# A change to a kernel

A Trainium2 kernel in raw Bass. Each change is traced through the code before it is run; then its result is given, and at the end why.

## The inputs

From the reference program:

~~~python
D_MODEL = 1024
BATCH = 1
SEQ = 256
DEPTH = 2
DEC_BATCH = 8
DEC_SEQ = 8
PAST_LEN = 2048
PAGE_SIZE = 128
MIX_WIDTH = D_MODEL
SGU_HEADS = 4
SGU_WIDTH = MIX_WIDTH // 2
SGU_HEAD_DIM = SGU_WIDTH // SGU_HEADS
CHUNK = 128
POOL_WINDOWS = (2, 4, 8, 16)
POOL_GROUPS = len(POOL_WINDOWS)
POOL_WIDTH = MIX_WIDTH - SGU_WIDTH
POOL_GROUP_DIM = POOL_WIDTH // POOL_GROUPS
POOL_BUF = max(POOL_WINDOWS) - 1
IN_WIDTH = 2 * SGU_WIDTH + POOL_WIDTH
D_FF = 7 * D_MODEL // 2
N_EXPERTS = 8
TOP_K = 2
N_DENSE = (DEPTH + 1) // 2
N_MOE = DEPTH // 2
EPS = 1e-6
kernel_name = 'hybrid_sgu_pool_adaln_decoder_step'
_drawn_inputs = setup_inputs
def setup_inputs(seed: int = 0) -> dict:
    key = jax.random.key(seed)
    ks = jax.random.split(key, 32)
    f32 = jnp.float32
    nrm = lambda k, shape, s: jax.random.normal(k, shape, f32) * s
    gain = lambda k, shape: 1.0 + nrm(k, shape, 0.02)
    return {
        'x_prompt': nrm(ks[0], (BATCH, SEQ, D_MODEL), 1.0),
        'x_sample': nrm(ks[1], (DEC_BATCH, DEC_SEQ, D_MODEL), 1.0),
        'state_pool': nrm(ks[2], (DEPTH, DEC_BATCH, POOL_BUF, POOL_WIDTH), 1.0),
        'c_prompt': nrm(ks[3], (BATCH, D_MODEL), 1.0),
        'c_sample': nrm(ks[4], (DEC_BATCH, D_MODEL), 1.0),
        'norm1_g': gain(ks[5], (DEPTH, D_MODEL)),
        'norm2_g': gain(ks[6], (DEPTH, D_MODEL)),
        'ada_w': nrm(ks[7], (DEPTH, D_MODEL, 6 * D_MODEL), 0.5 * D_MODEL ** -0.5),
        'ada_b': nrm(ks[8], (DEPTH, 6 * D_MODEL), 0.02),
        'w_in': nrm(ks[9], (DEPTH, D_MODEL, IN_WIDTH), D_MODEL ** -0.5),
        'v_norm_g': gain(ks[10], (DEPTH, SGU_WIDTH)),
        'v_norm_b': nrm(ks[11], (DEPTH, SGU_WIDTH), 0.02),
        'sgu_w': nrm(ks[12], (DEPTH, SGU_HEADS, CHUNK, CHUNK), CHUNK ** -0.5),
        'sgu_b': 1.0 + nrm(ks[13], (DEPTH, SGU_HEADS, CHUNK), 0.1),
        'pool_w': nrm(ks[14], (DEPTH, POOL_GROUPS, POOL_GROUP_DIM, POOL_GROUP_DIM), POOL_GROUP_DIM ** -0.5),
        'pool_scale': 1.0 + nrm(ks[15], (DEPTH, POOL_WIDTH), 0.1),
        'branch_a_g': gain(ks[16], (DEPTH, SGU_WIDTH)),
        'branch_b_g': gain(ks[17], (DEPTH, POOL_WIDTH)),
        'w_out': nrm(ks[18], (DEPTH, MIX_WIDTH, D_MODEL), MIX_WIDTH ** -0.5),
        'ffn_w1': nrm(ks[19], (N_DENSE, D_MODEL, D_FF), D_MODEL ** -0.5),
        'ffn_w3': nrm(ks[20], (N_DENSE, D_MODEL, D_FF), D_MODEL ** -0.5),
        'ffn_w2': nrm(ks[21], (N_DENSE, D_FF, D_MODEL), D_FF ** -0.5),
        'router_w': nrm(ks[22], (N_MOE, D_MODEL, N_EXPERTS), D_MODEL ** -0.5),
        'moe_w1': nrm(ks[23], (N_MOE, N_EXPERTS, D_MODEL, D_FF), D_MODEL ** -0.5),
        'moe_w3': nrm(ks[24], (N_MOE, N_EXPERTS, D_MODEL, D_FF), D_MODEL ** -0.5),
        'moe_w2': nrm(ks[25], (N_MOE, N_EXPERTS, D_FF, D_MODEL), D_FF ** -0.5),
        'final_g': gain(ks[26], (D_MODEL,)),
    }
def setup_inputs(seed=0):
    import zlib
    import numpy as np
    out = dict(_drawn_inputs(seed))
    spreads = {}
    factors = {'norm2_g': 3.449,
     'v_norm_g': 2.907,
     'v_norm_b': 2.82,
     'branch_a_g': 6.145,
     'branch_b_g': 6.316,
     'final_g': 2.777}
    for name, (base, spread) in spreads.items():
        noise = np.random.default_rng([zlib.crc32(name.encode()), seed]).standard_normal(out[name].shape)
        drawn = base * np.exp(spread * noise) if base else spread * noise
        out[name] = __import__('jax').numpy.asarray(drawn.astype(out[name].dtype))
    for name, factor in factors.items():
        out[name] = (out[name] * factor).astype(out[name].dtype)
    return out
~~~

## The kernel

This version passes the check below. Parts that the changes do not touch are left out, as marked.

~~~python
from contextlib import ExitStack
import numpy as np
import concourse.bass as bass
import concourse.mybir as mybir
F32 = mybir.dt.float32
F32R = mybir.dt.float32r
I32 = mybir.dt.int32
U32 = mybir.dt.uint32
ALU = mybir.AluOpType
ACT = mybir.ActivationFunctionType
AX = mybir.AxisListType
P = 128
D = 1024
KD = D // P
DEPTH = 2
NP_TOK = 256
NSEQ = 8
TS = 8
NS_TOK = NSEQ * TS
T = NP_TOK + NS_TOK
VBLK = (0, P, T - P)
BLK = [P, P, NS_TOK]
NBLK = len(BLK)
ROWS = 1 + NSEQ
# ... lines 25 to 29 left out
HALF = 512
# ... lines 31 to 41 left out
RAW = 6
SPL = 3
EXTRA_MAX = 4
NI = E + EXTRA_MAX
AHEAD = 2
# ... lines 47 to 69 stand in the diff
for part in PARTS:
    if part[0] == "ada":
        for _ in range(part[1]):
            KIND.append((True, n_plain))
            n_plain += 1
    else:
        START.setdefault(part[0:2], len(KIND))
        START_S.setdefault(part[0:2], n_split)
        for _ in range(part[2]):
            KIND.append((False, n_split))
            n_split += 1
U_OF_PLAIN = [u for u, (plain, _) in enumerate(KIND) if plain]
U_OF_SPLIT = [u for u, (plain, _) in enumerate(KIND) if not plain]
U_MOE, S_MOE = len(KIND), n_split
# ... lines 84 to 87 left out
def build_program(nc):
    shapes = {
        'x_prompt': (1, NP_TOK, D), 'x_sample': (NSEQ, TS, D), 'state_pool': (DEPTH, NSEQ, BUF, HALF),
        'c_prompt': (1, D), 'c_sample': (NSEQ, D), 'norm1_g': (DEPTH, D), 'norm2_g': (DEPTH, D),
        'ada_w': (DEPTH, D, 6 * D), 'ada_b': (DEPTH, 6 * D), 'w_in': (DEPTH, D, 3 * HALF),
        'v_norm_g': (DEPTH, HALF), 'v_norm_b': (DEPTH, HALF), 'sgu_w': (DEPTH, H, P, P), 'sgu_b': (DEPTH, H, P),
        'pool_w': (DEPTH, H, P, P), 'pool_scale': (DEPTH, HALF), 'branch_a_g': (DEPTH, HALF),
        'branch_b_g': (DEPTH, HALF), 'w_out': (DEPTH, D, D), 'ffn_w1': (1, D, DFF), 'ffn_w3': (1, D, DFF),
# ... lines 96 to 98 left out
    out_shapes = [(1, NP_TOK, D), (NSEQ, TS, D), (DEPTH, 1, BUF, HALF), (DEPTH, NSEQ, BUF, HALF),
                  (DEPTH, 1, P, HALF), (DEPTH, NSEQ, TS, HALF)]
# ... lines 101 to 103 left out
    d['mod_rows'] = nc.dram_tensor("mod_rows", (3, KD * ROWS, P), F32, kind="Internal").ap()
    d['item_rows'] = nc.dram_tensor("item_rows", (NI * P, D), F32, kind="Internal").ap()
    o = [nc.dram_tensor(f"out_{i}", s, F32, kind="ExternalOutput").ap() for i, s in enumerate(out_shapes)]
    with ExitStack() as ctx:
        write_program(nc, ctx, d, o)
def write_program(nc, ctx, d, o):
    def sb(name, shape, dt=F32):
        return ctx.enter_context(nc.sbuf_tensor(name, shape, dt))
    def sem(name):
        return ctx.enter_context(nc.semaphore(name))
# ... lines 114 to 117 left out
    raw = sb("raw", [P, RAW, KB, B])
# ... lines 119 to 137 left out
    (h_hi, h_lo, g_hi, g_lo), (xs_hi, xs_lo, gt_hi, gt_lo, gt2_hi, gt2_lo, slot_sel, scale_row, shift_row) = views(
        "split", F32R,
        [(KD, T), (KD, T), (KB, T), (KB, T)],
        [(KD, P), (KD, P), (KB, P), (KB, P), (KB, P), (KB, P), (D,), (D,), (D,)])
    scale_row, shift_row = scale_row.bitcast(F32), shift_row.bitcast(F32)
# ... lines 143 to 155 left out
    ident = sb("ident", [P, P])
# ... lines 157 to 160 left out
    (vng, vnb, pw, gw, gs), (x_tok,) = views(
        "mix", F32, [(HALF,), (HALF,), (H, P), (DEPTH, H, P), (DEPTH, H, NS_TOK)], [(NBLK, D)])
# ... lines 163 to 226 left out
    gt2p = sp_[:].rearrange("p l a b c -> p (l a b c)")[:, 0:D]
# ... lines 228 to 230 left out
    mrow = gt2s[:, 0:3 * P].rearrange("p (j c) -> p j c", c=P)
    scale_s, shift_s = e_y[0:NS_TOK], pp[:].rearrange("p a b -> p (a b)")[0:NS_TOK, 0:D]
    mod_cols = [gain[:, 1, 1].rearrange("p k r -> p (k r)"),
# ... lines 234 to 243 left out
    ps = ctx.enter_context(nc.psum_tensor("ps", [P, 8, 512], F32))
    raw_in = [sem(f"raw_in{i}") for i in range(RAW)]
# ... lines 246 to 248 left out
    plain_used = sem("plain_used")
# ... lines 250 to 260 left out
    half_in = [sem(f"half_in{i}") for i in range(RAW)]
# ... lines 262 to 269 left out
    mod_add = sem("mod_add")
# ... lines 271 to 310 left out
    xtok_cp = sem("xtok_cp")
    gain_ready = sem("gain_ready")
    rows_tr = sem("rows_tr")
# ... lines 314 to 319 stand in the diff
    oh0_ready = sem("oh0_ready")
    tok_rec = sem("tok_rec")
    xg_scaled = sem("xg_scaled")
# ... lines 323 to 325 left out
    xg_done = sem("xg_done")
# ... lines 327 to 386 left out
    def _(sp):
        def load(u, src, dst=None):
            if u >= RAW:
                plain, n = KIND[u - RAW]
                sp.wait_ge(plain_used if plain else lo_ready, n + 1)
            sp.dma_start(raw[:, u % RAW] if dst is None else dst, src).then_inc(raw_in[u % RAW], 16)
        def load_ada(g, i0, i1):
            l, part, _ = GROUPS[g]
            for i in range(i0, i1):
                u = U_OF_PLAIN[GROUP_AT[g] + i]
                if g <= FIRST_B:
                    half = [d['ada_w'][l][P * k:P * (k + 1), 0:GROUP_COLS].rearrange("p (c h n) -> p c h n", c=2, h=2)[:, :, g, :]
                            for k in (2 * i, 2 * i + 1)]
                    load(u, half[0], raw[:, u % RAW, 0:2])
                    sp.dma_start(raw[:, u % RAW, 2:4], half[1]).then_inc(half_in[u % RAW], 16)
                elif g in CHUNK:
                    load(u, d['ada_w'][l][2 * P * i:2 * P * (i + 1), D * CHUNK[g]:D * (CHUNK[g] + 1)].rearrange(
                        "(q p) n -> p q n", p=P), raw[:, u % RAW].rearrange("p (q c) n -> p q (c n)", q=2))
                else:
                    load(u, d['ada_w'][l][P * i:P * (i + 1), GROUP_COLS * part:GROUP_COLS * (part + 1)],
                         raw[:, u % RAW].rearrange("p k n -> p (k n)"))
# ... lines 408 to 412 left out
        def load_first_mixer():
            load_ada(FIRST_A, 0, 4)
            load_in(0, 0)
            load_in(0, 1)
            load_ada(FIRST_B, 0, 4)
            load_in(0, 2)
            load_in(0, 3)
            load_ada(SELF_A[0], 0, 4)
            load_in(0, 4)
            load_ada(SELF_A[0], 4, 8)
            load_in(0, 5)
            load_ada(SELF_B[0], 0, 4)
            for j in range(N_OUT):
                load_out(0, j)
        def load_next_mixer():
            load_in(1, 0)
            load_ada(SELF_A[1], 0, 6)
            load_in(1, 1)
# ... lines 431 to 439 stand in the diff
            sp.dma_start(xtok[:, b, :], d['x_prompt'][0, b * P:(b + 1) * P, :]).then_inc(x_in, 16)
        sp.dma_start(xtok[0:NS_TOK, 2, :], d['x_sample'].rearrange("b t d -> (b t) d")).then_inc(x_in, 16)
        load_first_mixer()
        w = (d['ffn_w1'][0], d['ffn_w3'][0], d['ffn_w2'][0])
        for j, src in enumerate(step_units(*w, 0)):
            if j == 2:
                load_ada(GATE2, 0, 4)
                load_ada(NEXT, 0, 6)
            if j == 3:
                load_ada(NEXT, 6, 8)
            load(U_OF_SPLIT[S_FFN + j], src)
        sp.wait_ge(plain_used, GROUP_AT[NEXT + 1])
        sp.wait_ge(lo_ready, S_FFN + 3)
        with sp.Fori(1, NSTEP) as s:
            for j, src in enumerate(dyn_units(*w, s)):
                sp.wait_ge(lo_ready, s * 6 + (S_FFN + 4 - 6 + j - RAW + 1))
                slot = (U_FFN + 4 + j) % RAW
                sp.dma_start(raw[:, slot], src).then_inc(raw_in[slot], 16)
        for j, src in enumerate(step_units(*w, NSTEP)):
            load(U_FFN + 4 + 6 * (NSTEP - 1) + j, src)
        load_next_mixer()
        def load_item(i, e, j0=0, j1=N_FFN):
# ... lines 462 to 467 stand in the diff
            for j, src in enumerate(step_units(*w, 0)):
                if j0 <= j < j1:
                    put(j, src)
            if j1 < N_FFN:
                return
            with sp.Fori(1, NSTEP) as s:
                for j, src in enumerate(dyn_units(*w, s)):
# ... lines 475 to 494 stand in the diff
        n_items = sp.value_load(table[0:1, EXTRA_MAX:EXTRA_MAX + 1], min_val=E, max_val=E + EXTRA_MAX)
        with sp.If(n_items > E):
            with sp.Fori(E, n_items) as i:
                ex = sp.value_load(table[0:1, bass.ds(i - E, 1)], min_val=0, max_val=E - 1)
                load_item(i, ex)
            sp.nop()
        for b in range(NBLK):
            n = BLK[b]
            sp.wait_ge(y_done, b + 1)
            dst = o[0][0, b * P:(b + 1) * P, :] if b < 2 else o[1].rearrange("b t d -> (b t) d")
            sp.dma_start(dst, y1[b][0:n]).then_inc(y_stored, 16)
        sp.wait_ge(y_stored, 16 * NBLK)
        sp.wait_ge(stored, 16 * DEPTH * 3)
        sp.wait_ge(v_stored, 16 * DEPTH * 2)
    @block.gpsimd
    def _(gp):
# ... lines 511 to 515 left out
        def load_layer(l):
            gp.dma_start(pw[:], d['pool_w'][l].rearrange("g c e -> c g e")).then_inc(layer_in, 16)
            gp.dma_start(g_bias[:].rearrange("p h t -> p (h t)"),
                         d['sgu_b'][l].rearrange("h t -> (h t)").partition_broadcast(P)).then_inc(layer_in, 16)
            gp.dma_start(vng[:], d['v_norm_g'][l].partition_broadcast(P)).then_inc(layer_in, 16)
            gp.dma_start(vnb[:], d['v_norm_b'][l].partition_broadcast(P)).then_inc(layer_in, 16)
        g = nc.gpsimd
        g.memset(cT[:], 0.0).then_inc(c_zero, 1)
        step(g.memset(ident[:], 0.0))
        step(g.affine_select(out=ident[:], in_=ident[:], compare_op=ALU.not_equal, fill=1.0, base=0,
# ... lines 526 to 547 left out
        for b in range(NSEQ):
            for l in range(DEPTH):
                gp.dma_start(gs_raw[b * TS:(b + 1) * TS, l * H:(l + 1) * H, NS_TOK + b * TS:NS_TOK + (b + 1) * TS],
                             d['sgu_w'][l, :, 0:TS, 0:TS].rearrange("h t s -> t h s")).then_inc(aux_in, 16)
        gp.wait_ge(plain_used, GROUP_AT[FIRST_B + 1])
        gp.dma_start(buf_raw[0:NSEQ * BUF], d['state_pool'].rearrange("l b r c -> (b r) l c")).then_inc(buf_in, 16)
        load_layer(0)
        gp.wait_ge(prep_cp, 4)
        for l in range(DEPTH):
# ... lines 557 to 566 left out
            if l == 0:
                for j in range(DEPTH):
                    gp.dma_start(o[3][j, :, 0:BUF - TS, :], d['state_pool'][j, :, TS:BUF, :]).then_inc(stored, 16)
# ... lines 570 to 572 left out
                g.affine_select(out=gs[:], in_=gs[:], compare_op=ALU.is_ge, fill=0.0, base=P - NS_TOK,
                                pattern=[[0, DEPTH * H], [1, NS_TOK]], channel_multiplier=-1).then_inc(masked, 1)
# ... lines 575 to 579 left out
            gp.dma_start(o[5][l].rearrange("b t c -> (b t) c"), v_norm[NS_TOK:P, 2, :]).then_inc(v_stored, 16)
            gp.wait_ge(st_cp, l + 1)
            gp.dma_start(o[2][l, 0], pst[NS_TOK:NS_TOK + BUF]).then_inc(stored, 16)
            gp.dma_start(o[3][l, :, BUF - TS:, :], pst[0:NS_TOK]).then_inc(stored, 16)
# ... lines 584 to 592 left out
        for k in range(0, KD, 2):
            gp.wait_ge(x_new, 2 * KD // 2 + k // 2 + 1)
            g.tensor_tensor(xs_scaled[:, k:k + 2, :].rearrange("p k (b t) -> p k b t", t=TS),
                            x[:, k:k + 2, NP_TOK:T].rearrange("p k (b t) -> p k b t", t=TS),
                            gain[:, 1, 1, k:k + 2, 1:ROWS].unsqueeze(3).to_broadcast([P, 2, NSEQ, TS]),
# ... lines 598 to 610 left out
        for b in range(NBLK):
            n = BLK[b]
            gp.wait_ge(tok_cp, NBLK + b + 1)
            gp.dma_start(d['tok_rows'][b * P:b * P + n, :], htok[0:n, b, :]).then_inc(tok_out, 16)
        gp.dma_start(fgain, d['final_g'].partition_broadcast(P)).then_inc(fg_in, 16)
# ... lines 616 to 621 left out
        ins.then_inc(slot_ready, 1)
        gp.wait_ge(counted, 1)
        n_items = gp.value_load(table[0:1, EXTRA_MAX:EXTRA_MAX + 1], min_val=E, max_val=NI)
        gp.wait_ge(tok_out, 16 * NBLK)
# ... lines 626 to 631 stand in the diff
            gp.wait_ge(idx_cp, i + 1)
            g.nop().then_inc(idx_seen, 1)
            fetch()
# ... lines 635 to 642 left out
        def fetch_outputs(b, j, y, arrived):
            n = BLK[b]
# ... lines 645 to 653 left out
        gp.dma_start(slot_row, d['slot_rows'].rearrange("p b -> (p b)").partition_broadcast(P)).then_inc(slots_in, 16)
        for b in range(1, NBLK):
            gp.wait_ge(lo_ready, n_items * N_FFN + (S_MOE - 46 + 12 * b))
# ... lines 657 to 659 left out
        gp.wait_ge(lo_ready, n_items * N_FFN + (S_MOE - 4))
# ... lines 661 to 665 left out
    def _(act):
        a = nc.scalar
        cur = [0]
        def hi(s, n=None):
            u = U_OF_SPLIT[s]
            act.wait_ge(raw_in[u % RAW], 16 * (u // RAW + 1))
            if s >= SPL:
                act.wait_ge(split_used, s - SPL + 1)
            a.activation(w_hi[:, s % SPL], raw[:, u % RAW], ACT.Copy).then_inc(hi_ready, 1)
        def hi_loop(u0, s0, j, t, per):
            act.wait_ge(raw_in[(u0 + j) % RAW], t * 16 + 16 * ((u0 + j) // RAW + 1))
            act.wait_ge(split_used, per + (s0 + j - SPL + 1))
            a.activation(w_hi[:, (s0 + j) % SPL], raw[:, (u0 + j) % RAW], ACT.Copy).then_inc(hi_ready, 1)
# ... lines 679 to 690 left out
        def ada_rows(g):
            act.wait_ge(plain_used, GROUP_AT[g + 1])
            if g >= 1:
                act.wait_ge(row_tr, g)
            a.activation(modrow[:], ps[:, ROW_BANK[g], :], ACT.Copy).then_inc(row_out, 1)
        def std(n, bank, width):
            act.wait_ge(ssum, n + 1)
            a.activation(stdt[:], ps[:, bank, 0:T], ACT.Sqrt, scale=1.0 / width, bias=eps[:]).then_inc(std_ready, 1)
        def first_std():
# ... lines 700 to 709 left out
            a.activation(v_std[0:NS_TOK, 2:3], v_mv[0:NS_TOK, 2, 0:1], ACT.Sqrt, scale=1.0 / D,
                         bias=eps[0:NS_TOK]).then_inc(std_ready, 1)
# ... lines 712 to 723 left out
        def norm_affine(l, which):
            n = 2 * l + which
            for b in range(KD // 2):
# ... lines 727 to 735 left out
                a.activation(h_hi[:, 2 * b:2 * b + 2, 0:T], hf[:, 2 * b:2 * b + 2, :], ACT.Copy).then_inc(hhi, 1)
        def first_hi(b0):
            for b in range(b0, b0 + 2):
                act.wait_ge(scaled, b + 1)
                a.activation(h_hi[:, 2 * b:2 * b + 2, 0:T], hf[:, 2 * b:2 * b + 2, :], ACT.Copy).then_inc(hhi, 1)
        def mix_hi(l, k0, n_mix):
            for k in range(0, H, 2):
                act.wait_ge(mixed, n_mix + k // 2 + 1)
                a.activation(h_hi[:, k0 + k:k0 + k + 2, 0:T], hf[:, k0 + k:k0 + k + 2, :], ACT.Copy).then_inc(mixed_hi, 1)
# ... lines 745 to 748 left out
        def p_copies(l, used):
            act.wait_ge(split_used, used)
            a.activation(pp[:, :, PADP:], ps[:, 0:H, 0:NP_TOK], ACT.Copy).then_inc(p_out, 1)
# ... lines 752 to 755 left out
            a.activation(sps[:, :, NS_TOK:], ps[:, 0:H, NP_TOK - BUF:NP_TOK], ACT.Copy).then_inc(p_out, 1)
        def state_copy(l):
# ... lines 758 to 760 left out
            a.activation(pst[0:NEWROWS], ps[0:NEWROWS, 1, :], ACT.Copy).then_inc(st_cp, 1)
# ... lines 762 to 771 left out
        def project_in_first():
# ... lines 773 to 782 left out
            ada_rows(SELF_A[0])
            act.wait_ge(prep_tr, 13)
            pool_norm(0)
        def project_in_next():
            s = S_IN[1]
            hi_to(s + 2)
            ada_rows(SELF_A[1])
# ... lines 790 to 802 left out
        def mixer(l):
            act.wait_ge(split_used, S_IN[l] + N_IN)
            a.activation(uT[:], ps[:, 0:H, 0:T], ACT.Gelu_apprx_tanh).then_inc(u_out, 1)
            if l:
                ada_rows(SELF_B[1])
            mix_hi(l, H, 4 * l)
            hi_to(S_OUT[l] + 2)
# ... lines 810 to 816 stand in the diff
            hi_to(S_OUT[l] + 3)
            act.wait_ge(ya_done, l + 1)
            for k in range(0, H, 2):
                a.activation(sq[:, k:k + 2, :], uT[:, k:k + 2, :], ACT.Square).then_inc(sq_ready, 1)
            std(4 * l + 2, 0, HALF)
            mix_hi(l, 0, 4 * l + 2)
            hi_to(S_OUT[l] + N_OUT)
# ... lines 824 to 829 left out
        ada_rows(FIRST_A)
# ... lines 831 to 833 left out
        ada_rows(FIRST_B)
# ... lines 835 to 842 left out
        def ffn_hi(used, mul, out=g_hi):
            act.wait_ge(split_used, used)
            act.wait_ge(f_mul, mul)
            a.activation(out[:, 0:KB, :], g_f[:], ACT.Copy).then_inc(f_hi, 1)
        s0 = S_FFN
        ada_rows(GATE2)
        hi_to(s0 + 3)
        ada_rows(NEXT)
# ... lines 851 to 875 left out
        for j in range(AHEAD):
            hi_loop(U_MOE, S_MOE, j, 0, 0)
        def tok_square(b, half):
            n = BLK[b]
            act.wait_ge(xtok_tr, half * NBLK + b + 1)
            a.activation(x_tok[0:n, b, half * HALF:(half + 1) * HALF], ps[0:n, 4 * half + b, :], ACT.Square,
                         accum_out=tok_ss[0:n, half, b:b + 1]).then_inc(tok_sq, 1)
        for b in range(NBLK):
            tok_square(b, 0)
# ... lines 885 to 890 stand in the diff
            act.wait_ge(tok_sq, NBLK + 2 + b)
            a.activation(tok_sd[0:n, b:b + 1], tok_ss[0:n, 1, b:b + 1], ACT.Sqrt, scale=1.0 / D,
                         bias=tok_sb[0:n, b:b + 1]).then_inc(tok_std, 1)
        act.wait_ge(s_mm, 1)
        a.activation(s_tok[:, 0, :], ps[:, 7, 0:E], ACT.Copy).then_inc(s_cp, 1)
        a.activation(s_tok[0:NS_TOK, 1, :], ps[0:NS_TOK, 7, E:2 * E], ACT.Copy).then_inc(s_cp, 1)
        act.wait_ge(tok_rec, 1)
        for half in range(2):
            cols = slice(half * HALF, (half + 1) * HALF)
            for b in range(NBLK):
                n = BLK[b]
                act.wait_ge(xg_done, half * NBLK + b + 1)
                a.activation(htok[0:n, b, cols], htok[0:n, b, cols], ACT.Copy,
                             scale=tok_rs[0:n, b:b + 1]).then_inc(xg_scaled, 1)
        for b in range(NBLK):
# ... lines 906 to 913 stand in the diff
        def xs_split_hi(n, banks=XS_BANK):
            for half in range(2):
                act.wait_ge(xs_tr, n + half)
                a.activation(xs_hi[:, half * KB:(half + 1) * KB, :],
                             ps[:, banks[half], :].rearrange("p (b c) -> p b c", c=P), ACT.Copy).then_inc(xhi, 1)
        xs_split_hi(1, XS_BANK0)
        def e_item(i, last):
            def e_up(j, s=None):
                k = i * N_FFN if s is None else i * N_FFN + s * 6
                turn = i * (N_FFN // RAW) if s is None else i * (N_FFN // RAW) + s
                hi_loop(U_MOE, S_MOE, j, turn, k)
            def e_silu_step(s):
                act.wait_ge(split_used, i * N_FFN + (S_MOE + 2) if s is None else i * N_FFN + s * 6 + (S_MOE - 2 + 2))
                act.wait_ge(e_mu, i * NSTEP + 1 if s is None else i * NSTEP + s + 1)
                a.activation(e_silu[:], ps[:, 0, :], ACT.Silu).then_inc(e_si, 1)
            def gt_split(n, out):
                act.wait_ge(e_tr, n)
                a.activation(out, ps[:, 2, :].rearrange("p (a b) -> p a b", b=P), ACT.Copy).then_inc(e_hi, 1)
# ... lines 932 to 943 left out
            act.wait_ge(split_used, i * N_FFN + (S_MOE + N_FFN - 4))
            if last:
                gt_split(i * NSTEP + NSTEP, gt2_hi)
                e_up(N_FFN - 1)
                for c in range(2):
                    act.wait_ge(split_used, i * N_FFN + (S_MOE + N_FFN - 1 + c))
                    a.activation(ey_hi[:, c * B:(c + 1) * B], ps[:, 3 + c, :], ACT.Copy).then_inc(last_hi, 1)
# ... lines 951 to 956 left out
            act.wait_ge(split_used, i * N_FFN + (S_MOE + N_FFN - 1))
            act.wait_ge(y_free, i + 1)
            a.activation(e_y[:, 0:B], ps[:, 3, :], ACT.Copy)
            act.wait_ge(split_used, i * N_FFN + (S_MOE + N_FFN))
            a.activation(e_y[:, B:D], ps[:, 4, :], ACT.Copy).then_inc(y_cp, 1)
# ... lines 962 to 979 left out
    def _(ve):
# ... lines 981 to 1007 left out
        v.tensor_copy(cT[:, :, 0:ROWS],
                      ps[:, 0, 0:KD * ROWS].rearrange("p (k r) -> p k r", r=ROWS)).then_inc(prep_cp, 1)
# ... lines 1010 to 1021 left out
        def buffers_in(l):
            ve.wait_ge(prep_tr, 11 + l)
            v.tensor_copy(sp_[:, l, :, :, 0:BUF],
                          ps[:, 7, 0:H * NSEQ * BUF].rearrange("p (g b r) -> p g b r", g=H, r=BUF)).then_inc(prep_cp, 1)
# ... lines 1026 to 1030 left out
        def ada_add(g):
            ve.wait_ge(row_tr, g + 1)
            l, part, _ = GROUPS[g]
            chunks = slice(2 * KD * part, 2 * KD * (part + 1))
            biases = vec[:, l, R_ADAB + 2 * KD * part:R_ADAB + 2 * KD * (part + 1)]
            if g in CHUNK:
                rows = ps[:, TURN_BANK[g], :].rearrange("p (m q h r) -> p q h m r", m=4, q=2, h=2)[:, :, :, :, 0:ROWS]
                out = mod[:, l, KD * CHUNK[g]:KD * (CHUNK[g] + 1), :].rearrange("p (h m) r -> p h m r", h=2)
                bias = vec[:, l, R_ADAB + KD * CHUNK[g]:R_ADAB + KD * (CHUNK[g] + 1)].rearrange("p (h m) -> p h m", h=2)
                step(v.tensor_tensor(out, rows[:, 0], bias.unsqueeze(3).to_broadcast([P, 2, 4, ROWS]), ALU.add))
                v.tensor_tensor(out, out, rows[:, 1], ALU.add).then_inc(mod_add, 1)
                return
            if g > FIRST_B:
                rows = ps[:, TURN_BANK[g], :].rearrange("p (m j r) -> p j m r", m=4, j=4)[:, :, :, 0:ROWS]
                v.tensor_tensor(mod[:, l, chunks, :].rearrange("p (j m) r -> p j m r", m=4), rows,
                                biases.rearrange("p (j m) -> p j m", m=4).unsqueeze(3).to_broadcast([P, 4, 4, ROWS]),
                                ALU.add).then_inc(mod_add, 1)
                return
            rows = ps[:, TURN_BANK[g], :].rearrange("p (m q c r) -> p q c m r", m=4, q=2, c=2)
            out = mod[:, l, chunks, :].rearrange("p (c h m) r -> p h c m r", c=2, h=2)[:, g]
            bias = biases.rearrange("p (c h m) -> p h c m", c=2, h=2)[:, g]
            step(v.tensor_tensor(out, rows[:, 0, :, :, 0:ROWS], bias.unsqueeze(3).to_broadcast([P, 2, 4, ROWS]), ALU.add))
            v.tensor_tensor(out, out, rows[:, 1, :, :, 0:ROWS], ALU.add).then_inc(mod_add, 1)
        def first_gain(half):
            ve.wait_ge(mod_add, half + 1)
# ... lines 1056 to 1059 left out
        def ada_gain(l, which):
            ve.wait_ge(mod_add, (SELF_B[l] if which else NEXT) + 1)
# ... lines 1062 to 1203 left out
        def mixer(l):
# ... lines 1205 to 1218 left out
            step(v.tensor_tensor(gated[:, :, NP_TOK:T].rearrange("p h (n t) -> p h n t", t=TS),
                                 ps[:, 0:H, NP_TOK:T].rearrange("p h (n t) -> p h n t", t=TS),
                                 g_bias[:, :, 0:TS].unsqueeze(2).to_broadcast([P, H, NSEQ, TS]), ALU.add))
            v.tensor_tensor(uT[:], uT[:], gated, ALU.mult).then_inc(ya_done, 1)
            lo_to(S_OUT[l] + 3)
            if l == 0:
                ada_add(SELF_B[0])
# ... lines 1226 to 1229 left out
        def residual_part(l, mod_chunk, k, src):
# ... lines 1231 to 1234 left out
            step(v.tensor_tensor(smp[:].rearrange("p k (b t) -> p k b t", t=TS),
                                 src[:, :, NP_TOK:T].rearrange("p k (b t) -> p k b t", t=TS),
                                 gt[:, :, 1:ROWS].unsqueeze(3).to_broadcast([P, 2, NSEQ, TS]), ALU.mult))
            step(v.tensor_tensor(x[:, k:k + 2, NP_TOK:T], x[:, k:k + 2, NP_TOK:T], smp[:], ALU.add))
        def residual(l, mod_chunk, k, src):
# ... lines 1240 to 1245 left out
            step(v.tensor_tensor(smp[:].rearrange("p k (b t) -> p k b t", t=TS),
                                 src[:, :, NP_TOK:T].rearrange("p k (b t) -> p k b t", t=TS),
                                 gt[:, :, 1:ROWS].unsqueeze(3).to_broadcast([P, 2, NSEQ, TS]), ALU.mult))
# ... lines 1249 to 1255 stand in the diff
                n = BLK[b]
                ve.wait_ge(tok_sq, half * (NBLK + 1) + b + 1)
                v.tensor_tensor(htok[0:n, b, cols], ps[0:n, 4 * half + b, :],
                                (scale_row if b < 2 else scale_s)[0:n, cols], ALU.mult).then_inc(xg_done, 1)
        def project_out(l):
            s = S_OUT[l]
            lo_to(s + 4)
            for c in range(2):
                if l == 0:
                    lo_to(S_FFN + 1 + c)
                else:
                    lo_loop(U_MOE, S_MOE, c, 0)
# ... lines 1268 to 1449 left out
            step(ins)
            v.tensor_tensor(y_gate[:], part[:, :, 0], part[:, :, 1], ALU.add).then_inc(pos_int, 1)
        def early_part(q):
# ... lines 1453 to 1459 stand in the diff
                step(v.tensor_tensor(y0[b][0:n], y0[b][0:n], x_tok[0:n, b, :], ALU.add))
        def e_item(i, last, first=False):
            def e_lo_unit(j, s=None):
                lo_loop(U_MOE, S_MOE, j, i * N_FFN if s is None else i * N_FFN + s * 6)
            def e_mul(s):
                if s is None:
                    ve.wait_ge(split_used, i * N_FFN + (S_MOE + 4))
                    ve.wait_ge(e_si, i * NSTEP + 1)
                else:
                    ve.wait_ge(split_used, i * N_FFN + s * 6 + (S_MOE - 2 + 4))
# ... lines 1470 to 1490 left out
                    e_lo_unit(5, s)
            elif first:
                for s in range(1, NSTEP - 1):
# ... lines 1494 to 1505 stand in the diff
                    e_step(s)
                    e_lo_unit(5, s)
            e_step(NSTEP - 1)
# ... lines 1509 to 1511 left out
            e_lo_unit(N_FFN - 1)
            if not last:
                e_lo_unit(N_FFN)
                e_lo_unit(N_FFN + 1)
# ... lines 1516 to 1528 left out
        for c in range(2):
            cols = slice(c * B, (c + 1) * B)
            ve.wait_ge(last_hi, c + 1)
            v.tensor_tensor(ey_lo[:, cols], ps[:, 3 + c, :], ey_hi[:, cols].bitcast(F32), ALU.subtract).then_inc(last_lo, 1)
        def y_total(b):
            n = BLK[b]
            row = (gt2p if b < 2 else gt2s)[0:n]
# ... lines 1536 to 1554 left out
    def _(pe):
        t_ = nc.tensor
# ... lines 1557 to 1569 left out
        def ada(g, i0, i1):
            n_units = GROUPS[g][2]
            for i in range(i0, i1):
                if i == 0 and g > FIRST_B:
                    pe.wait_ge(row_out, GATE2 if g == NEXT else g)
                u = U_OF_PLAIN[GROUP_AT[g] + i]
                pe.wait_ge(raw_in[u % RAW], 16 * (u // RAW + 1))
                if g <= FIRST_B:
                    pe.wait_ge(half_in[u % RAW], 16 * (u // RAW + 1))
                for j in range(4):
                    k = 2 * i + j // 2 if n_units == 4 else i
                    ins = t_.matmul(ps[QROWS * j:QROWS * (j + 1), ROW_BANK[g], :], cT[:, k, :], raw[:, u % RAW, j, :],
                                    start=(i == 0), stop=(i == n_units - 1))
                ins.then_inc(plain_used, 1)
        def ada_tr(g):
            pe.wait_ge(row_out, g + 1)
            if g >= 1:
                pe.wait_ge(mod_add, g)
            for m in range(4):
                ins = t_.transpose(ps[:, TURN_BANK[g], m * P:(m + 1) * P], modrow[:, m * P:(m + 1) * P], ident[:])
            ins.then_inc(row_tr, 1)
# ... lines 1591 to 1639 left out
        def buffer_tr(l):
            if l == 0:
                pe.wait_ge(buf_in, 16)
                pe.wait_ge(mod_add, FIRST_B + 1)
# ... lines 1644 to 1649 left out
        def gates_tr():
            pe.wait_ge(aux_in, 16 * 2 * NSEQ)
# ... lines 1652 to 1750 left out
        def by_pairs(n, w, bank0):
            wh, wl = w
            for b in range(KB // 2):
                for wt, ht, ready in ((wh, h_hi, hhi), (wh, h_lo, None), (wl, h_hi, None)):
                    if ready is None:
# ... lines 1756 to 1758 left out
                    for k in (2 * b, 2 * b + 1):
                        for m in range(4):
                            ins = t_.matmul(ps[:, bank0 + m, 0:T], wt[:, k, m * P:(m + 1) * P], ht[:, k, 0:T],
                                            start=(k == 0 and ready is not None), stop=False)
            ins.then_inc(split_used, 1)
        def by_parts(s, turn):
            wh, wl = w_hi[:, s % SPL], w_lo[:, s % SPL]
            pe.wait_ge(hi_ready, s + 1)
            for q, (wt, ht) in enumerate(((wh, h_hi), (wh, h_lo), (wl, h_hi))):
                if q == 2:
                    pe.wait_ge(lo_ready, s + 1)
                for k in range(KB):
# ... lines 1771 to 1774 left out
                    if q == 1 and k == 2:
                        ada_tr(turn)
# ... lines 1777 to 1780 left out
        def project_in_next():
            s = S_IN[1]
            by_pairs(2, unit(s), 0)
            ada(SELF_A[1], 6, 8)
# ... lines 1785 to 1791 stand in the diff
                    pe.wait_ge(p_out, 4)
                    pe.wait_ge(d_done, 2)
                    pe.wait_ge(layer_in, 128)
                    for gi in range(3):
                        mix_pool(1, gi)
                if j == 4:
                    pe.wait_ge(yb_done, H + 1)
# ... lines 1799 to 1805 stand in the diff
                    pe.wait_ge(v_out, 2)
                    sum_pairs(2, 4)
                w = unit(s + j)
# ... lines 1809 to 1811 left out
        def state_rows(l):
            for gi in range(H):
                ins = t_.transpose(ps[0:NEWROWS, 1, gi * P:(gi + 1) * P], sps[:, gi, :], ident[:])
            ins.then_inc(st_tr, 1)
        def mix_gate(l, h):
            hc = slice(h * P, (h + 1) * P)
            for n in range(2):
                t_.matmul(ps[:, h, n * P:(n + 1) * P], v_norm[:, n, hc], gw[:, l, h, :], start=True, stop=True)
            ins = t_.matmul(ps[:, h, NP_TOK:T], v_norm[NS_TOK:P, 2, hc], gs[NS_TOK:P, l, h, :], start=True, stop=True)
            if h == H - 1:
                ins.then_inc(gate_mm, 1)
        def mix_pool(l, gi):
            dj, djs = (wb, wsb) if gi % 2 == 0 else (wa, wsa)
            out = ps[:, POOL_BANK[gi], :]
            t_.matmul(out[:, 0:NP_TOK], pw[:, gi, :], dj[:, gi, PADP:], start=True, stop=True)
# ... lines 1827 to 1840 stand in the diff
            for h in range(H):
                mix_gate(l, h)
                if l and h == 0:
                    ada_tr(SELF_B[1])
                if l and h == H - 2:
                    mod_rows()
        def x_transpose(b, k):
            n = BLK[b]
            return t_.transpose(ps[0:n, 4 * (k // KB) + b, (k % KB) * P:(k % KB + 1) * P], x[:, k, b * P:b * P + n],
                                ident[:])
        def sample_logits(k0, k1):
            for k in range(k0, k1):
                if k % 2 == 0:
                    pe.wait_ge(xs_scale, k // 2 + 1)
                t_.matmul(ps[0:NS_TOK, LOGIT_BANK, 2 * E:3 * E], xs_scaled[:, k, :], rw[:, k, :], start=False, stop=False)
        def block_logits(b, k0, k1):
            for k in range(k0, k1):
                ins = t_.matmul(ps[:, LOGIT_BANK, b * E:(b + 1) * E], x[:, k, b * P:(b + 1) * P], rwg[:, k, :],
# ... lines 1859 to 1864 left out
        def first_rows(part):
# ... lines 1866 to 1871 left out
            elif part == NBLK:
                block_logits(0, 0, KB)
            elif part == NBLK + 1:
                sample_logits(0, KB)
            elif part == NBLK + 2:
                block_logits(1, 0, KB)
        def project_out(l):
            s = S_OUT[l]
            if l:
                pe.wait_ge(mod_add, SELF_B[1] + 1)
                pe.wait_ge(rows_cp, 2)
            else:
                pe.wait_ge(mod_add, SELF_A[0] + 1)
                pe.wait_ge(row_out, SELF_B[0] + 1)
            for q, (r, c) in enumerate(OUT_ORDER):
                wh, wl = unit(s + q)
                if q == 1:
                    pe.wait_ge(std_ready, 4 * l + 3)
                    pe.wait_ge(mod_add, SELF_B[l] + 1)
# ... lines 1891 to 1956 left out
        for j in range(4):
            if j == 2:
                pe.wait_ge(mod_add, NEXT + 1)
# ... lines 1960 to 1988 left out
        for m in range(4):
            mc = slice(m * P, (m + 1) * P)
# ... lines 1991 to 2000 left out
        ada(SELF_A[1], 0, 1)
        sum_ranges(8, KD - 2, KD).then_inc(ssum, 1)
        ada(SELF_A[1], 1, 2)
        spread_ranges(2)
        ada(SELF_A[1], 2, 6)
# ... lines 2006 to 2015 left out
            for k in range(KB + 2 if b < 2 else KB, KD):
                ins = x_transpose(b, k)
            ins.then_inc(xtok_tr, 1)
        t_.matmul(ps[:, 7, 0:E], ident[0:ROWS, 0:1].to_broadcast([ROWS, P]), s_rows[0:ROWS], start=True, stop=True)
# ... lines 2020 to 2030 stand in the diff
        t_.matmul(ranks, ones[:], upto[:].rearrange("p b e -> p (b e)"), start=True, stop=False)
# ... lines 2032 to 2038 stand in the diff
                n = BLK[b]
                pe.wait_ge(tok_cp, half * NBLK + b + 1)
                for k in range(KB):
                    at = half * HALF + k * P
# ... lines 2043 to 2045 left out
        def xs_transpose():
            for half in range(2):
                for k in range(KB):
                    at = half * HALF + k * P
                    ins = t_.transpose(ps[:, XS_BANK[half], k * P:(k + 1) * P], xs_tok[:, at:at + P], ident[:])
                ins.then_inc(xs_tr, 1)
        def item_tokens():
            pe.wait_ge(slot_ready, 1)
            for q in range(2 * NBLK):
                n = BLK[q % NBLK]
# ... lines 2056 to 2058 left out
        def e_item(i, first=False, last=False):
            def e_unit(j, s=None):
                k = i * N_FFN if s is None else i * N_FFN + s * 6
                pe.wait_ge(lo_ready, k + (S_MOE + j + 1))
                return w_hi[:, (S_MOE + j) % SPL], w_lo[:, (S_MOE + j) % SPL]
            def e_up(w, r, bank):
                for k in range(KB):
                    kk = r * KB + k
                    ins = mm3(ps[:, bank, :], xs_hi[:, kk, :], xs_lo[:, kk, :], w[0][:, k, :], w[1][:, k, :],
                              kk == 0, kk == KD - 1)
                ins.then_inc(split_used, 1)
            def e_transpose(n):
                pe.wait_ge(e_mu, n + 1)
                for m in range(KB):
                    ins = t_.transpose(ps[:, 2, m * P:(m + 1) * P], e_g[:, m * P:(m + 1) * P], ident[:])
# ... lines 2074 to 2079 left out
            def e_step(s, j0, sreg, first_, tail=False):
                pe.wait_ge(e_si, i * NSTEP + s)
                e_up(e_unit(j0, sreg), 0, 0)
                e_up(e_unit(j0 + 1, sreg), 1, 0)
# ... lines 2084 to 2087 left out
                e_up(e_unit(j0 + 2, sreg), 0, 1)
                e_up(e_unit(j0 + 3, sreg), 1, 1)
# ... lines 2090 to 2092 left out
                e_down(e_unit(j0 + 4, sreg), 0, first_, False)
                if tail:
                    e_transpose(i * NSTEP + s + 1)
                e_down(e_unit(j0 + 5, sreg), 1, first_, False)
            for j in range(4):
# ... lines 2098 to 2110 stand in the diff
                    e_step(s, -2, s, False)
            e_step(NSTEP - 1, 4 + 6 * (NSTEP - 2), None, False, True)
            pe.wait_ge(e_lo, i * NSTEP + NSTEP)
            for c in range(2):
# ... lines 2115 to 2122 left out
        for b in range(NBLK):
            n = BLK[b]
            pe.wait_ge(y_in[b], 16)
            for c in range(2):
                t_.matmul(ps[0:n, LAST_BANK[b][c], :], ident[0:n, 0:n], y1[b][0:n, c * B:(c + 1) * B], start=True, stop=False)
            if b == 0:
                pe.wait_ge(sel_ready, 1)
            for c in range(2):
                cols, sel = slice(c * B, (c + 1) * B), slot_sel[:, b * P:b * P + n]
# ... lines 2132 to 2143 left out
~~~

## The check

Each version is built for the chip and then run in the instruction-level simulator with its race detector on. The run must end, and the outputs must be finite and agree with the reference within bounds. A version can fail by a data race, a semaphore race, a deadlock, NaN or inf, wrong values, a read of memory that it has not written, or a refusal by the build. The simulator fills memory that was never written with NaN and refuses most reads of bytes that still belong to an earlier tile. The race detector takes semaphore waits and drains, with what follows from them, as order. Queue order serves between TensorE's matmuls and transposes, except in the row-tile case below; on another engine it does not order a compute instruction's write after an earlier compute instruction's read, whatever the distance. It also counts as data races, when nothing orders them, two engines on one PSUM bank and 32-partition quadrant, reads included; two matmuls from different row tiles of one tiling mode into one bank and quadrant; and two Pool instructions in which different Q7 cores both read or both write the same 16 partitions, the cores being counted from each operand's start partition. A wait on an engine's compute instruction covers its earlier compute instructions. Most reads of SBUF or PSUM bytes last written under another tensor's name are refused, padding included.

## Change 1, to the kernel above

~~~diff
--- before.py
+++ after.py
@@ -47,23 +47,24 @@
 PAD = 4
 N_IN, N_OUT, N_FFN = 6, 4, 6 * NSTEP
 GROUP_COLS = 4 * B
-GROUPS = [(0, 0, 4), (0, 0, 4), (0, 1, 8), (0, 2, 4), (0, 2, 4), (1, 0, 8), (1, 1, 8), (1, 2, 8)]
+GROUPS = [(0, 0, 4), (0, 0, 4), (0, 1, 8), (0, 2, 4), (0, 2, 4), (1, 0, 8), (1, 1, 8), (1, 2, 4), (1, 2, 4)]
 GROUP_AT = [sum(n for _, _, n in GROUPS[:g]) for g in range(len(GROUPS) + 1)]
 FIRST_A, FIRST_B = 0, 1
 SELF_A, SELF_B = [2, 6], [3, 7]
 GATE2, NEXT = 4, 5
-CHUNK = {SELF_B[0]: 4, GATE2: 5}
+LAST_GATE = 8
+CHUNK = {SELF_B[0]: 4, GATE2: 5, SELF_B[1]: 4, LAST_GATE: 5}
 IN_ORDER = [[(0, 0), (0, 1), (1, 0), (1, 1), (0, 2), (1, 2)], [(0, 0), (1, 0), (0, 1), (1, 1), (0, 2), (1, 2)]]
 FIRST_MIXER = [("ada", 4), ("in", 0, 2), ("ada", 4), ("in", 0, 2), ("ada", 4), ("in", 0, 1), ("ada", 4), ("in", 0, 1),
                ("ada", 4), ("out", 0, N_OUT)]
-NEXT_MIXER = [("in", 1, 1), ("ada", 6), ("in", 1, 1), ("ada", 2)] + [("in", 1, 1), ("ada", 2)] * 4 + [("out", 1, N_OUT)]
+NEXT_MIXER = [("in", 1, 1), ("ada", 6), ("in", 1, 1), ("ada", 2)] + [("in", 1, 1), ("ada", 1)] * 4 + [("out", 1, N_OUT), ("ada", 4)]
 PARTS = FIRST_MIXER + [("ffn", 0, 2), ("ada", 10), ("ffn", 0, 1), ("ada", 2), ("ffn", 0, N_FFN - 3)] + NEXT_MIXER
 OUT_ORDER = [(1, 1), (1, 0), (0, 0), (0, 1)]
 POOL_BANK = [1, 2, 3, 2]
 LAST_BANK = [(0, 1), (6, 7), (2, 5)]
 XS_BANK, XS_BANK0, LOGIT_BANK, RANK_BANK, IDX_BANK = (6, 7), (3, 7), 3, 7, 5
-ROW_BANK = [6, 7, 7, 7, 4, 7, 4, 7]
-TURN_BANK = [5, 7, 5, 1, 4, 5, 5, 5]
+ROW_BANK = [6, 7, 7, 7, 4, 7, 4, 7, 1]
+TURN_BANK = [5, 7, 5, 1, 4, 5, 5, 5, 6]
 KIND = []
 START, START_S = {}, {}
 n_plain = n_split = 0
@@ -314,6 +315,7 @@
     rows_cp = sem("rows_cp")
     rows_out = sem("rows_out")
     rows_in = sem("rows_in")
+    gate_in = sem("gate_in")
     xs_scale = sem("xs_scale")
     tok_sq = sem("tok_sq")
     tok_std = sem("tok_std")
@@ -431,9 +433,10 @@
             load_ada(SELF_A[1], 6, 8)
             for j in range(2, N_IN):
                 load_in(1, j)
-                load_ada(SELF_B[1], 2 * j - 4, 2 * j - 2)
+                load_ada(SELF_B[1], j - 2, j - 1)
             for j in range(N_OUT):
                 load_out(1, j)
+            load_ada(LAST_GATE, 0, 4)
         sp.dma_start(crow[0:1, :], d['c_prompt']).then_inc(c_in, 16)
         sp.dma_start(crow[1:ROWS, :], d['c_sample']).then_inc(c_in, 16)
         for b in range(2):
@@ -462,6 +465,11 @@
             w = (d['moe_w1'][0, e], d['moe_w3'][0, e], d['moe_w2'][0, e])
             def put(j, src, s=None):
                 n = i * N_FFN + (S_MOE + j - RAW + 1)
+                if j1 < N_FFN or j0:
+                    if s is None and j < 2:
+                        n = S_MOE - 1 + j
+                    elif s is None and j < RAW:
+                        sp.wait_ge(plain_used, n_plain - 4 + j - 1)
                 sp.wait_ge(lo_ready, n if s is None else n + s * 6)
                 slot = (U_MOE + j) % RAW
                 sp.dma_start(raw[:, slot], src).then_inc(raw_in[slot], 16)
@@ -475,20 +483,19 @@
                     put(4 - 6 + j, src, s)
             for j, src in enumerate(step_units(*w, NSTEP)):
                 put(4 + 6 * (NSTEP - 1) + j, src)
-        sp.wait_ge(plain_used, n_plain)
-        load_item(0, 0, 0, 3)
+        load_item(0, 0, 0, 2)
         sp.wait_ge(rows_cp, 2)
-        sp.dma_start(d['mod_rows'].rearrange("j q c -> q j c"), mrow[0:KD * ROWS]).then_inc(rows_out, 16)
+        sp.dma_start(d['mod_rows'][0:2].rearrange("j q c -> q j c"), mrow[0:KD * ROWS, 0:2]).then_inc(rows_out, 16)
         sp.wait_ge(pool_mm, H * DEPTH)
         sp.wait_ge(d_done, DEPTH)
         sp.wait_ge(rows_out, 16)
-        for j, (wide, narrow) in enumerate(((scale_row, scale_s), (shift_row, shift_s), (gt2p, gt2s[0:NS_TOK]))):
+        for j, (wide, narrow) in enumerate(((scale_row, scale_s), (shift_row, shift_s))):
             by_row = d['mod_rows'][j].rearrange("(k r) c -> r k c", r=ROWS)
             sp.dma_start(wide.rearrange("p (k c) -> p k c", c=P), by_row[0].partition_broadcast(P)).then_inc(rows_in, 16)
             for b in range(NSEQ):
                 sp.dma_start(narrow[b * TS:(b + 1) * TS].rearrange("p (k c) -> p k c", c=P),
                              by_row[1 + b].partition_broadcast(TS)).then_inc(rows_in, 16)
-        load_item(0, 0, 3)
+        load_item(0, 0, 2)
         with sp.Fori(1, E) as e:
             load_item(e, e)
         sp.wait_ge(routed, 1)
@@ -626,6 +633,16 @@
         gp.wait_ge(idx_ready, 1)
         step(g.tensor_copy(idx_now[:], idx[:, 1:2]))
         fetch()
+        gp.wait_ge(rows_cp, 3)
+        gp.dma_start(d['mod_rows'][2], mrow[0:KD * ROWS, 2]).then_inc(rows_out, 16)
+        gp.wait_ge(rows_out, 32)
+        by_row = d['mod_rows'][2].rearrange("(k r) c -> r k c", r=ROWS)
+        for q in (slice(0, P // 2), slice(P // 2, P)):
+            gp.dma_start(gt2p[q].rearrange("p (k c) -> p k c", c=P),
+                         by_row[0].partition_broadcast(P // 2)).then_inc(gate_in, 16)
+        for b in range(NSEQ):
+            gp.dma_start(gt2s[b * TS:(b + 1) * TS].rearrange("p (k c) -> p k c", c=P),
+                         by_row[1 + b].partition_broadcast(TS)).then_inc(gate_in, 16)
         with gp.Fori(0, n_items - 2) as i:
             gp.wait_ge(xs_tr, i * 2 + 4)
             g.tensor_copy(idx_now[:], idx[:, bass.ds(i + 2, 1)]).then_inc(idx_cp, 1)
@@ -810,7 +827,7 @@
             if l:
                 act.wait_ge(rows_tr, 1)
                 a.activation(s_rows[0:ROWS], ps[0:ROWS, 6, 3 * P:3 * P + E], ACT.Copy).then_inc(rows_cp, 1)
-                a.activation(mrow[0:KD * ROWS], ps[0:KD * ROWS, 6, 0:3 * P].rearrange("p (j c) -> p j c", c=P),
+                a.activation(mrow[0:KD * ROWS, 0:2], ps[0:KD * ROWS, 6, 0:2 * P].rearrange("p (j c) -> p j c", c=P),
                              ACT.Copy).then_inc(rows_cp, 1)
             if l == 0:
                 ada_rows(SELF_B[0])
@@ -885,6 +902,10 @@
         act.wait_ge(tok_sq, NBLK)
         a.activation(tok_sb[:], tok_ss[:, 0, :], ACT.Identity, scale=1.0 / D, bias=eps[:]).then_inc(tok_sq, 1)
         for b in range(NBLK):
+            n = BLK[b]
+            act.wait_ge(xg_done, b + 1)
+            a.activation(x_tok[0:n, b, 0:HALF], ps[0:n, b, :], ACT.Copy).then_inc(xtok_cp, 1)
+        for b in range(NBLK):
             tok_square(b, 1)
         for b in range(NBLK):
             n = BLK[b]
@@ -906,8 +927,8 @@
             n = BLK[b]
             act.wait_ge(tok_sq, 2 * NBLK + 1)
             act.wait_ge(xg_done, NBLK + b + 1)
-            a.activation(x_tok[0:n, b, 0:HALF], ps[0:n, b, :], ACT.Copy)
             a.activation(x_tok[0:n, b, HALF:D], ps[0:n, 4 + b, :], ACT.Copy).then_inc(xtok_cp, 1)
+        ada_rows(LAST_GATE)
         act.wait_ge(top_done, 1)
         a.activation(etop[:], dtop[:], ACT.Exp).then_inc(exp_done, 1)
         a.activation(v_std[:, 0:1], eps[:], ACT.Silu).then_inc(y_cp, 1)
@@ -1249,7 +1270,7 @@
             v.tensor_tensor(x[:, k:k + 2, NP_TOK:T], x[:, k:k + 2, NP_TOK:T], smp[:], ALU.add).then_inc(x_new, 1)
             pairs[0] += 1
         def rows_half(half):
-            ve.wait_ge(rows_in, 16 * 3 * (1 + NSEQ))
+            ve.wait_ge(rows_in, 16 * 2 * (1 + NSEQ))
             ve.wait_ge(v_stored, 32 * DEPTH)
             cols = slice(half * HALF, (half + 1) * HALF)
             for b in range(NBLK):
@@ -1453,7 +1474,8 @@
             b, n = q // 2, BLK[q // 2]
             if q % 2 == 0:
                 ve.wait_ge(y_early[b], 16)
-                ve.wait_ge(xtok_cp, NBLK)
+                ve.wait_ge(xtok_cp, 2 * NBLK)
+                ve.wait_ge(gate_in, 16 * (2 + NSEQ))
                 step(v.scalar_tensor_tensor(out=y0[b][0:n], in0=y0[b][0:n], scalar=y_gate[0:n, 0, b:b + 1],
                                             in1=(gt2p if b < 2 else gt2s)[0:n], op0=ALU.mult, op1=ALU.mult))
             else:
@@ -1494,12 +1516,16 @@
                     e_step(s)
                     if s == 1:
                         find_places()
+                    if s == 2:
+                        ada_add(LAST_GATE)
                     if s == 3:
                         extra_items()
                     if s == 4:
                         token_gates()
                     if s == 5:
                         sort_places()
+                        ve.wait_ge(rows_tr, 2)
+                        v.tensor_copy(mrow[0:KD * ROWS, 2], ps[0:KD * ROWS, 6, 0:P]).then_inc(rows_cp, 1)
                     e_lo_unit(5, s)
             else:
                 with ve.Fori(1, NSTEP - 1) as s:
@@ -1785,7 +1811,7 @@
             by_parts(s + 1, SELF_A[1])
             for j in range(2, N_IN):
                 if j == 3 or j == 5:
-                    ada(SELF_B[1], 2 * j - 6, 2 * j - 4)
+                    ada(SELF_B[1], j - 3, j - 2)
                 if j == 2:
                     pe.wait_ge(mod_add, SELF_A[1] + 1)
                 if j == 3:
@@ -1799,7 +1825,7 @@
                     state_rows(1)
                     pe.wait_ge(yb_done, H + 2)
                     mix_pool(1, 3)
-                    ada(SELF_B[1], 2, 4)
+                    ada(SELF_B[1], 1, 2)
                     pe.wait_ge(st_cp, 2)
                     pe.wait_ge(yb_done, 2 * H)
                 if j == 5:
@@ -1827,14 +1853,14 @@
             t_.matmul(out[:, NP_TOK:T], pw[:, gi, :], djs[:, gi, :, BUF:], start=True, stop=True).then_inc(pool_mm, 1)
         def mod_rows():
             pe.wait_ge(gain_ready, 1)
-            for j in range(3):
+            for j in range(2):
                 t_.transpose(ps[0:KD * ROWS, 6, j * P:(j + 1) * P], mod_cols[j], ident[:])
             for k in range(KD):
                 ins = t_.matmul(ps[0:ROWS, 6, 3 * P:3 * P + E], mod[:, 1, 3 * KD + k, :], rw[:, k, :], start=(k == 0),
                                 stop=(k == KD - 1))
             ins.then_inc(rows_tr, 1)
         def mixer(l):
-            ada(SELF_B[l], 6 if l else 2, 8 if l else 4)
+            ada(SELF_B[l], 3 if l else 2, 4)
             pe.wait_ge(masked, 1)
             pe.wait_ge(v_done, l + 1)
             pe.wait_ge(u_out, l + 1)
@@ -2020,11 +2046,9 @@
         t_.matmul(ps[0:NS_TOK, 7, E:2 * E], s_sel[0:ROWS], s_rows[0:ROWS], start=True,
                   stop=True).then_inc(s_mm, 1)
         logits(KB + 2, KD).then_inc(log_mm, 1)
-        def keep_busy(bank, n):
-            for _ in range(n):
-                t_.matmul(ps[:, bank, 0:T], ident[:], x[:, 0, 0:T], start=True, stop=True)
         pe.wait_ge(s_cp, 2)
-        keep_busy(RANK_BANK, 3)
+        pe.wait_ge(xtok_cp, NBLK)
+        ada(LAST_GATE, 0, 3)
         pe.wait_ge(chosen_r, 1)
         last = slice(0, NS_TOK)
         ranks = ps[:, RANK_BANK, 2 * P:2 * P + (NBLK + 1) * E]
@@ -2032,7 +2056,7 @@
         t_.matmul(ranks[:, 0:2 * E], below[:], chosen[:, 0:2, :].rearrange("p b e -> p (b e)"), start=False, stop=False)
         t_.matmul(ranks[:, 2 * E:3 * E], below[last, :], chosen[last, 2, :], start=False, stop=False)
         t_.matmul(ranks[:, 3 * E:4 * E], ones[last, :], chosen[last, 2, :], start=False, stop=True).then_inc(rank_mm, 1)
-        keep_busy(LOGIT_BANK, 1)
+        ada(LAST_GATE, 3, 4)
         pe.wait_ge(oh0_ready, 1)
         for half in range(2):
             for b in range(NBLK):
@@ -2098,13 +2122,17 @@
                 if j < 2:
                     pe.wait_ge(xlo, i * 2 + (j + 1))
                 if first and j == 0:
-                    pe.wait_ge(xtok_cp, NBLK)
+                    pe.wait_ge(xtok_cp, 2 * NBLK)
                 e_up(e_unit(j), j % 2, j // 2)
             e_step(1, 4, None, True)
             if first:
                 for s in range(2, NSTEP - 1):
+                    if s == 2:
+                        ada_tr(LAST_GATE)
                     if s == 4:
                         item_tokens()
+                        pe.wait_ge(mod_add, LAST_GATE + 1)
+                        t_.transpose(ps[0:KD * ROWS, 6, 0:P], mod_cols[2], ident[:]).then_inc(rows_tr, 1)
                     e_step(s, 4 + 6 * (s - 1), None, False)
             else:
                 with pe.Fori(2, NSTEP - 1) as s:
~~~

### Trace

1. The diff in order.
 - Constants: the last group `(1, 2, 8)` becomes two `(1, 2, 4)`. `LAST_GATE = 8` is new, with `ROW_BANK` 1 and `TURN_BANK` 6. `SELF_B[1]` and `LAST_GATE` join `CHUNK` as chunks 4 and 5.
 - Semaphore `gate_in` is new.
 - SP: `SELF_B[1]` loads one unit per `in`. `LAST_GATE` loads after `out`. `put` has special waits. The rows transfer covers two rows, not three.
 - Pool: the third row goes through `mod_rows[2]` into `gt2p` and `gt2s`.
 - Act: `mrow[.., 0:2]`; the first-half `x_tok` copy moves forward with its own increment; `ada_rows(LAST_GATE)`.
 - Vector: `rows_in` target, `xtok_cp`/`gate_in` waits, `ada_add(LAST_GATE)` at s=2, copy of bank 6 at s=5.
 - PE: `SELF_B[1]` split by ones, `mod_rows` for two, `keep_busy` replaced by `ada(LAST_GATE)`, `ada_tr` at s=2, transpose at s=4.

2. Unit counts. The tail of `NEXT_MIXER` was 6+2+8=16 plain units and is now 6+2+4+4=16, so `U_MOE` and `n_plain` are unchanged. The SP order in2, a0, in3, a1, in4, a2, in5, a3, out×4, g0..g3 equals `KIND`. PE consumes a0 at j=3 (`j - 3`=0), a1 at j=4, a2 at j=5 (`2,3`), a3 in `mixer(1)`: the same order. Closed.

3. Ring reuse. Units U_MOE-4..-1 are g0..g3, and -8..-5 are out0..out3. Does `put` guard each slot? Item unit j=0 takes the slot of U_MOE-6, out2, split index S_MOE-2. It needs `lo_ready` S_MOE-1, and `n = S_MOE - 1 + j` gives that. j=1 needs S_MOE and gets it. j=2 takes g0 and needs `plain_used` n_plain-3; `n_plain - 4 + j - 1` gives n_plain-3. j=5 gives n_plain. j=6 waits `lo_ready` S_MOE+1, unit 0 used. In later items the condition is false (`j0=0, j1=N_FFN`), and the old formula holds. Every slot is guarded.

4. Could SP block the rows transfer? `load_item(0,0,0,2)` waits for `lo_ready` S_MOE, the lo part of out3. Vector issues that in `project_out` by `lo_to(s + 4)` before the MoE units. `rows_in` is waited on in `rows_half`, which comes after. g2 waits on out0's lo part, and PE needs none of g0..g3 inside `project_out`. Units 2 and up wait on PE's `LAST_GATE` units, but the row DMAs are issued before them, and only `AHEAD`=2 item units are split that early. No cycle.

5. Chunk arithmetic. For a `CHUNK` group `load_ada` reads 2·128 rows by 1024 columns, i=0..3, as q and c. PE uses `k = 2 * i + j // 2`, so j=0,1 take k=2i and j=2,3 take k=2i+1. `ada_add` adds q=0 and q=1 over h=2, m=4, giving 8 columns of chunk 5. The indices agree.

6. Bank 1. `ada(LAST_GATE, 0, 3)` writes bank 1 after `pe.wait_ge(xtok_cp, NBLK)`. Earlier readers are the Act square, the Vector multiply and the Act copy. Act waited for `xg_done, b + 1` before the copy, so the wait covers all three. Unit 3 continues after the rank matmuls, which sit in bank 7. `e_up(.., 0, 1)` of item 0 overwrites bank 1: has Act copied the rows? `ada_rows(LAST_GATE)` stands on Act ahead of `xs_split_hi(1, XS_BANK0)`, and PE waits `xlo` 2 for j=1. The lo part subtracts the hi part, so it follows `xhi`, though the Vector wait itself is in omitted lines. Ordered on that footing.

7. Act's moved copy. `x_tok[.., 0:HALF]` is first written by `tok_square(b, 0)`; `act.wait_ge(tok_sq, NBLK)` drains those. The copy then waits for `xg_done` b+1, and Vector's half 0 waits for `tok_sq` b+1, already met. Act's `s_cp` now depends on Vector's `rows_half(0)`. A cycle through `s_cp` would arise only if Vector needed `s_cp` before `rows_half(0)`. Likewise `ada_rows(LAST_GATE)` waits on PE's unit 3, after `chosen_r`, while Act's Exp comes later; a cycle needs `chosen_r` to follow `exp_done`. Both call positions are left out; no printed line shows either.

8. Bank 6. It held second-half tokens of block 2. `ada_tr(LAST_GATE)` at s=2 comes after the item's `xtok_cp` 2·3=6 wait, which covers Act's reads and, through `xg_done`, Vector's. It waits for `row_out` 9 and `mod_add` 8. Vector adds at s=2 after `row_tr` 9, making `mod_add` 9. PE at s=4 waits for 9, then transposes 72 rows into bank 6, `rows_tr` 2. Vector at s=5 waits for 2 and copies. Vector issues `e_lo_unit(5, 5)` after that copy, and PE needs that unit in step 6, before the next item's xs transposes if these are in the omitted item tail. In item 0 xs uses banks 3 and 7. Closed as far as printed.

9. Semaphore counts. `rows_cp`: Act gives 1 and 2, Vector 3. SP's wait for 2 precedes its `rows_in` DMAs, which Vector needed before `rows_half`, hence before 3. `rows_out`: SP waits 16, Pool's second DMA starts after `rows_cp` 3, Pool waits 32. `rows_in`: 2·9 DMAs against `16 * 2 * (1 + NSEQ)`. `gate_in`: 2+8=10 DMAs, 160, matching the wait. The Trainium skill's DMA page says only the full count means all data landed, and each wait here is full.

10. `mrow` column 2 is `gt2s[0:72, 256:384]`, overwritten by the `gt2s` DMAs. Pool waits `rows_out` 32 first, so both reads of `mrow` have ended. `gt2p` lies on `sp_`; its readers closed by `pool_mm` and `d_done`, inherited through SP, `rows_in`, Vector and `rows_cp` 3. Both are SBUF, legal for DMA. `early_part` waits for `gate_in`.

11. Could Pool's wait for `rows_cp` 3 starve item 1? `fetch()` for index 1 is issued before it, and the later loop waits for `xs_tr` 4, which comes late in item 0's work. Vector reaches s=5 needing PE at s=4, which needs `slot_ready`, issued by Pool earlier. No cycle.

12. Lifetimes: `modrow`, `vec` and `mod` now live into item 0, and `cT` up to it. Their declarations are left out, so an alias cannot be excluded, and no printed line shows one. The removed `keep_busy` results were read by nobody printed; the rank group opens with its own `start=True`.

13. Weighing: ring counts, bank hand-overs and semaphore totals close. The riskiest new access is the `LAST_GATE` row data in bank 1 before `e_up`, closed by the `xlo` chain behind `ada_rows(LAST_GATE)`. The residual doubt is Vector's hidden order (a deadlock) or a hidden alias. The forecast is a pass.

Verdict before the run: it passes the check (chance of passing: 77 in 100).

### Result

The version failed with a data race.

~~~text
RaceCondition: Single-core race (core 0)
WRITE(raw) without proper synchronization with prior op READ(raw) which is PE instruction #3421, but this WRITE is only synchronized with PE instructions through #3420. The current op is SDMA packets on HWDGE queue of SP (qSPDynamicHW) engines 0,1,2,3,4,5,6,7,8,9,10,11,12,13,14,15 (#146 on engine 0).
Prior Instruction I-5312 :  PE Matmult wait:S[raw_in0]>=304 out=[dt.float32@ps_set+512:[[4096, 32], [1, 512]]] in=[dt.float32@raw_set:[[12288, 128], [1, 512]], dt.float32@cT_set+128:[[256, 128], [1, 32]]] start_tensor_calc=False stop_tensor_calc=False tile_size=(128, 32) tile_position=(0, 0) 
Current Instruction I-309 :  SP DMACopy out=[dt.float32@raw_set:[[12288, 128], [512, 4], [1, 512]], R64[SP_bcreg0_lo:SP_bcreg0_hi]] in=[dt.float32@in_moe_w1_set:R[SP_tmp_307][[3584, 128], [458752, 4], [1, 512]], R64[SP_bcreg0_lo:SP_bcreg0_hi]] queue=qSPDynamicHW mode=Copy oob_is_err=True cce_op=AluOpType.bypass single_packet=False ant_dge_precooked=True  update:S[raw_in0]+=16
~~~

## Why change 1 failed

Another version passed the same check. Against the failing version:

~~~diff
--- before.py
+++ after.py
@@ -316,6 +316,7 @@
     rows_out = sem("rows_out")
     rows_in = sem("rows_in")
     gate_in = sem("gate_in")
+    gate_out = sem("gate_out")
     xs_scale = sem("xs_scale")
     tok_sq = sem("tok_sq")
     tok_std = sem("tok_std")
@@ -468,7 +469,7 @@
                 if j1 < N_FFN or j0:
                     if s is None and j < 2:
                         n = S_MOE - 1 + j
-                    elif s is None and j < RAW:
+                    elif s is None and j < 4:
                         sp.wait_ge(plain_used, n_plain - 4 + j - 1)
                 sp.wait_ge(lo_ready, n if s is None else n + s * 6)
                 slot = (U_MOE + j) % RAW
@@ -478,6 +479,8 @@
                     put(j, src)
             if j1 < N_FFN:
                 return
+            if j0:
+                sp.wait_ge(plain_used, n_plain)
             with sp.Fori(1, NSTEP) as s:
                 for j, src in enumerate(dyn_units(*w, s)):
                     put(4 - 6 + j, src, s)
@@ -634,8 +637,8 @@
         step(g.tensor_copy(idx_now[:], idx[:, 1:2]))
         fetch()
         gp.wait_ge(rows_cp, 3)
-        gp.dma_start(d['mod_rows'][2], mrow[0:KD * ROWS, 2]).then_inc(rows_out, 16)
-        gp.wait_ge(rows_out, 32)
+        gp.dma_start(d['mod_rows'][2], mrow[0:KD * ROWS, 2]).then_inc(gate_out, 16)
+        gp.wait_ge(gate_out, 16)
         by_row = d['mod_rows'][2].rearrange("(k r) c -> r k c", r=ROWS)
         for q in (slice(0, P // 2), slice(P // 2, P)):
             gp.dma_start(gt2p[q].rearrange("p (k c) -> p k c", c=P),
~~~

The fault is the refill of `raw` for item units 4 and 5. The old `sp.wait_ge(plain_used, n_plain)` stood before every item load. The change replaces it with a wait inside `put`, under `elif s is None and j < RAW`. Only units 0 to 3 come from `step_units(*w, 0)`. Units 4 and 5 are issued by `put(4 - 6 + j, src, s)` with `s` set, so they skip that branch.

At `s`=1, unit 4 has `j`=-2. Its slot is that of U_MOE-2, which holds `LAST_GATE` unit 2, and its only wait is `lo_ready` S_MOE-1, already met. The last `plain_used` wait, from unit 3, is n_plain-2, the end of `LAST_GATE` unit 1.

The message agrees. `raw_in0` >= 304 is 16·19, so `u` is 108, slot 0. `cT_set+128` is k=4, hence i=2, j=0, in bank 1. SP is ordered through #3420, and #3421 is the first matmul of that unit.

In the repair, `if j0: sp.wait_ge(plain_used, n_plain)` before the loop cures it. Narrowing to `j < 4` alters nothing that runs.

A chip would be harmed too: the DMA can replace gate weights before TensorE reads them. The rule, that a refill must wait for the slot's last reader, comes from the code's ring and the message.

The trace in hindsight. Step 3 went wrong: "j=5 gives n_plain", then "Every slot is guarded". It assumed that units 4 and 5 pass through `put` with `s` equal to None. The printed `put(4 - 6 + j, src, s)` and `put(4 + 6 * (NSTEP - 1) + j, src)` show otherwise: with `N_FFN` = 6·NSTEP the last call supplies 2 units, the loop 6·(NSTEP-1), so `step_units(*w, 0)` supplies 4. Putting j=-2, s=1 into `n` gives S_MOE-1, a split-unit count that says nothing of plain units.

Unit 5 is open as well: it waits for `lo_ready` S_MOE while its slot holds `LAST_GATE` unit 3 (not named by the message). Step 4's "Units 2 and up wait on PE's `LAST_GATE` units" holds by a `plain_used` wait of their own for units 2 and 3 only: units 4 and 5 have no such wait of their own and inherit no more than the wait for `LAST_GATE` units 0 and 1. Step 13's claim that the ring counts close repeats the error of step 3.

Step 9 closed the shared `rows_out`. The passing version gives Pool its own `gate_out`, as the DMA page's "Dedicate one sem; must be 0 at first DMA use" asks; the printed chain through `rows_in` and `rows_cp` 3 does order the two uses, but that does not clear the shared `rows_out`, which already stands at 16 when Pool's DMA first increments it.

To carry over. When one blanket wait before a ring refill is replaced by waits chosen by index, go through every call that issues a refill, loop calls with shifted or negative indices included, and check that each slot's last reader is waited for on the right semaphore.
